# A change to a kernel

A Trainium2 kernel in Tile. Each change is traced through the code before it is run; then its result is given, and at the end why.

## The inputs

From the reference program:

~~~python
D_MODEL = 1024
BATCH = 1
SEQ = 256
DEPTH = 2
CHUNK = 64
Q_BLOCK = 128
ROPE_THETA = 10000.0
RMS_EPS = 1e-6
D_FF = 2816
DA_HEADS = 4
DA_HEAD_DIM = 64
DA_V_DIM = 2 * DA_HEAD_DIM
DA_WIDTH = DA_HEADS * DA_V_DIM
ML_HEADS = 4
ML_QK_DIM = 64
ML_V_DIM = 128
ML_WIDTH = ML_HEADS * ML_V_DIM
ML_CONV = 4
ML_QK_COLS = 2 * ML_HEADS * ML_QK_DIM
MIX_WIDTH = DA_WIDTH + ML_WIDTH
COLS = (DA_HEADS * 2 * DA_HEAD_DIM, DA_HEADS * 2 * DA_HEAD_DIM, DA_WIDTH,
        ML_QK_COLS, ML_WIDTH, ML_WIDTH, 2 * ML_HEADS)
SPLIT_IDX = tuple(int(s) for s in np.cumsum(COLS)[:-1])
IN_COLS = int(sum(COLS))
kernel_name = 'hybrid_diffattn_mlstm_macaron'
_drawn_inputs = setup_inputs
def setup_inputs(seed: int = 0) -> dict:
    key = jax.random.key(seed)
    ks = jax.random.split(key, 13)
    f32 = jnp.float32
    x = jax.random.normal(ks[0], (BATCH, SEQ, D_MODEL), f32)
    ffn_w_in = jax.random.normal(ks[1], (DEPTH, 2, D_MODEL, 2 * D_FF), f32) * D_MODEL ** -0.5
    ffn_w_out = jax.random.normal(ks[2], (DEPTH, 2, D_FF, D_MODEL), f32) * D_FF ** -0.5
    norm_gains = 1.0 + 0.05 * jax.random.normal(ks[3], (DEPTH, 6, D_MODEL), f32)
    mix_w_in = jax.random.normal(ks[4], (DEPTH, D_MODEL, IN_COLS), f32) * D_MODEL ** -0.5
    mix_w_out = jax.random.normal(ks[5], (DEPTH, MIX_WIDTH, D_MODEL), f32) * MIX_WIDTH ** -0.5
    da_lambda = 0.1 * jax.random.normal(ks[6], (DEPTH, 4, DA_HEAD_DIM), f32)
    da_subln_g = 1.0 + 0.05 * jax.random.normal(ks[7], (DEPTH, DA_V_DIM), f32)
    ml_conv_w = jax.random.normal(ks[8], (DEPTH, ML_CONV, ML_QK_COLS), f32) * ML_CONV ** -0.5
    ml_conv_b = 0.01 * jax.random.normal(ks[9], (DEPTH, ML_QK_COLS), f32)
    ml_gate_b = jnp.concatenate([
        0.1 * jax.random.normal(ks[10], (DEPTH, ML_HEADS), f32),
        jax.random.uniform(ks[11], (DEPTH, ML_HEADS), f32, minval=3.0, maxval=6.0)], axis=-1)
    ml_norm_g = 1.0 + 0.05 * jax.random.normal(ks[12], (DEPTH, ML_V_DIM), f32)
    return {'x': x, 'ffn_w_in': ffn_w_in, 'ffn_w_out': ffn_w_out, 'norm_gains': norm_gains,
            'mix_w_in': mix_w_in, 'mix_w_out': mix_w_out, 'da_lambda': da_lambda,
            'da_subln_g': da_subln_g, 'ml_conv_w': ml_conv_w, 'ml_conv_b': ml_conv_b,
            'ml_gate_b': ml_gate_b, 'ml_norm_g': ml_norm_g}
def setup_inputs(seed=0):
    import zlib
    import numpy as np
    out = dict(_drawn_inputs(seed))
    spreads = {}
    factors = {'ml_conv_b': 7.249}
    for name, (base, spread) in spreads.items():
        noise = np.random.default_rng([zlib.crc32(name.encode()), seed]).standard_normal(out[name].shape)
        drawn = base * np.exp(spread * noise) if base else spread * noise
        out[name] = __import__('jax').numpy.asarray(drawn.astype(out[name].dtype))
    for name, factor in factors.items():
        out[name] = (out[name] * factor).astype(out[name].dtype)
    return out
~~~

## The kernel

This version passes the check below. Parts that the changes do not touch are left out, as marked.

~~~python
import math
import numpy as np
import concourse.bass as bass
from concourse import mybir
F32 = mybir.dt.float32
F32R = mybir.dt.float32r
AF = mybir.ActivationFunctionType
ALU = mybir.AluOpType
AX = mybir.AxisListType
PSUM = bass.MemoryType.PSUM
P = 128
D = 1024
S = 256
NT = S // P
L = 2
DFF = 2816
NC_FF = DFF // 256
KT = D // P
CH = 64
EPS = 1e-6
BIG = -1.0e30
PIECES_FFN = 3 * NC_FF
MIX_GROUPS = (1536, 0, 512, 1024, 2048, 2560)
PIECES_MIX = 2 * len(MIX_GROUPS) + 4
PIECES_LAYER = 2 * PIECES_FFN + PIECES_MIX
def _lam_init(l):
    return 0.8 - 0.6 * math.exp(-0.3 * l)
def _pack(inp):
    f32 = np.float32
# ... lines 30 to 33 left out
    w = np.empty((L * PIECES_LAYER, P, 2048), f32)
    def ffn(at, l, f):
        a = w_in[l, f].reshape(2, 4, P, 2, NC_FF, 256)
        a = a.transpose(4, 0, 2, 1, 3, 5).reshape(NC_FF, 2, P, 2048)
        b = w_out[l, f].reshape(NC_FF, 2, P, D).transpose(0, 2, 1, 3).reshape(NC_FF, P, 2048)
        order = [a[0, 0], a[0, 1]]
        for c in range(1, NC_FF):
            order += [a[c, 0], a[c, 1], b[c - 1]]
        for piece in order + [b[NC_FF - 1]]:
            w[at] = piece
            at += 1
    for l in range(L):
        at = l * PIECES_LAYER
        ffn(at, l, 0)
        at += PIECES_FFN
        for n, lo in enumerate(MIX_GROUPS):
# ... lines 50 to 71 left out
    rope = np.stack([np.concatenate([cos, cos], 1), np.concatenate([-sin, sin], 1)])
# ... lines 73 to 75 left out
    first = (np.arange(S) % CH == 0)
    scan = np.stack([np.where(first, 0.0, 1.0), np.where(first, BIG, 0.0)]).astype(f32)
    arrays["ident"] = np.eye(P, dtype=f32)
    arrays["rope"] = np.ascontiguousarray(rope.reshape(2, NT, P, 64).transpose(2, 0, 1, 3).reshape(P, 256))
    arrays["mask"] = mask
    arrays["scan"] = np.ascontiguousarray(np.broadcast_to(scan.reshape(1, 512), (4, 512)))
    return arrays
class _Trunk:
    def __init__(self, tc, a, out, pools):
        self.tc, self.nc, self.a, self.out = tc, tc.nc, a, out
        self.const, self.wr, self.wl, self.wh, self.tr, self.k2, self.k4, self.ded, self.hp, self.sm, self.ps = pools
        self.piece_at = 0
        self.loaded = []
        self.n = 0
        self.turns = []
    def name(self, s):
        self.n += 1
        return f"{s}_{self.n}"
    TAGS = {"kT": ("kT", 1), "kwn": ("kwn", 2), "aT0": ("aT0", 1), "aT1": ("aT1", 1)}
    for _n in ("nat", "ra", "rb", "tmp", "y", "so", "xg"):
        TAGS[_n] = ("ev", 4)
    def t2(self, nm, shape=(P, 512), dt=F32):
        tag, bufs = self.TAGS.get(nm, ("k2", 4))
        return self.k2.tile(list(shape), dt, tag=tag, bufs=bufs, name=self.name(nm))
    def t4(self, nm, shape):
        return self.k4.tile(list(shape), F32, tag="k4", name=self.name(nm))
    def small(self, nm, shape, bufs=None):
        return self.sm.tile(list(shape), F32, tag=nm, name=self.name(nm))
    def bank(self, tag, shape=(P, 512)):
        return self.ps.tile(list(shape), F32, tag=tag, name=self.name(tag))
    def bank_pin(self):
        return self.ps.tile([P, 512], F32, tag="pin", bufs=2, name=self.name("pin"))
    def bank_tr(self, shape=(P, 512)):
        return self.ps.tile(list(shape), F32, tag="ptr", bufs=2, name=self.name("ptr"))
    def bank_bk(self, shape=(P, 512)):
        return self.ps.tile(list(shape), F32, tag="bk", bufs=4, name=self.name("bk"))
    def constants(self):
        nc, a = self.nc, self.a
        def ld(name, shape, src=None, eng=None):
            t = self.const.tile(shape, F32, name="c_" + name)
            (eng or nc.scalar).dma_start(t, a[name] if src is None else src)
            return t
        self.ident = ld("ident", [P, P])
        self.gpre = ld("gpre", [P, L * 3 * KT])
    def constants_mix(self):
        nc, a = self.nc, self.a
        def ld(name, shape, src=None):
            t = self.const.tile(shape, F32, name="c_" + name)
            nc.gpsimd.dma_start(t, a[name] if src is None else src)
            return t
        self.wg = ld("wg", [P, L, KT, 8])
        self.rope = ld("rope", [P, 2, NT, 64])
        self.convw = ld("convw", [P, L, 4, 4])
        self.convb = ld("convb", [P, L, 4])
        self.scan = ld("scan", [4, 2, S])
        self.gda = ld("gda", [P, L, P], a["gda"].partition_broadcast(P))
        self.gml = ld("gml", [P, L, P], a["gml"].partition_broadcast(P))
        self.gateb = ld("gateb", [P, L, 8], a["gateb"].partition_broadcast(P))
        for l in range(L):
            nc.gpsimd.tensor_scalar(self.gda[:, l, :], self.gda[:, l, :], 1.0 - _lam_init(l), None, op0=ALU.mult)
        nc.gpsimd.tensor_scalar(self.gml, self.gml, 0.5, None, op0=ALU.mult)
        self.wgh = self.const.tile([P, L, KT, 8], F32R, name="c_wgh")
        self.wgl = self.const.tile([P, L, KT, 8], F32R, name="c_wgl")
        nc.scalar.activation(self.wgh, self.wg, AF.Copy)
        nc.vector.tensor_tensor(self.wgl, self.wg, self.wgh.bitcast(F32), op=ALU.subtract)
        mraw = self.t2("mraw", (P, P))
        nc.gpsimd.dma_start(mraw, a["mask"])
        self.mask = self.const.tile([P, P], F32R, name="c_mask")
        self.identr = self.const.tile([P, P], F32R, name="c_identr")
        nc.scalar.activation(self.mask, mraw, AF.Copy)
        nc.scalar.activation(self.identr, self.ident, AF.Copy)
        lamv = self.t2("lamv", (P, L, 4, 64))
        nc.gpsimd.dma_start(lamv.rearrange("p l a b -> p l (a b)"), a["lam"].partition_broadcast(P))
        prod = self.t2("lamp", (P, L, 2, 64))
        nc.vector.tensor_tensor(prod, lamv[:, :, 0::2, :], lamv[:, :, 1::2, :], op=ALU.mult)
        sums = self.const.tile([P, L, 2], F32, name="c_lams")
        nc.vector.tensor_reduce(sums, prod, axis=AX.X, op=ALU.add)
        self.lamsum = sums
        self.neglam = self.const.tile([P, L], F32, name="c_neglam")
        self.ones4 = self.const.tile([4, P], F32, name="c_ones4")
        nc.gpsimd.memset(self.ones4, 1.0)
        self.hotp = self.const.tile([4, 2, P], F32, name="c_hotp")
        nc.vector.tensor_copy(self.hotp.rearrange("p a (b d) -> p (a b) d", b=2),
                              self.ident[0:4, 0:4].unsqueeze(2).broadcast_to([4, 4, 64]))
        self.qz = self.ded.tile([P, 2, 2, S], F32, name="qz")
        self.qd = self.ded.tile([P, 2, 2, S], F32, name="qd")
        self.vx = self.ded.tile([P, NT, 4, P + 1], F32, name="vx")
        self.wt = self.ded.tile([P, 2, 512], F32, name="wt")
        nc.gpsimd.memset(self.qz, 0.0)
        nc.gpsimd.memset(self.qd, 0.0)
        nc.gpsimd.memset(self.vx, 1.0)
    def after(self, ins, others):
        for o in others:
            self.tc.add_manual_dep(ins.ins, o.ins.name, mybir.DependencyInfo(
                mybir.DependencyClass.NoSync, mybir.DependencyReason.DATA), reason="turn")
    def piece(self):
        nc, i = self.nc, self.piece_at
        self.piece_at += 1
        raw = self.wr.tile([P, 2, 1024], F32, tag="wr", name=f"wr_{i}")
        nc.sync.dma_start(raw.rearrange("p a b -> p (a b)"), self.a["w"][i])
        parts = []
        for j in range(2):
            lo = self.wl.tile([P, 1024], F32R, tag="wl", name=f"wl_{i}_{j}")
            hi = self.wh.tile([P, 1024], F32R, tag="wh", name=f"wh_{i}_{j}")
            ia = nc.scalar.activation(hi, raw[:, j, :], AF.Copy)
            iv = nc.vector.tensor_tensor(lo, raw[:, j, :], hi.bitcast(F32), op=ALU.subtract)
            if self.turns:
                for oa, ov in self.turns.pop(0):
                    self.after(ia, [oa] if oa else [])
                    self.after(iv, [ov] if ov else [])
            parts.append((hi, lo))
        return parts
    @staticmethod
    def cols(piece, k):
        c = slice((k % 2) * 512, (k % 2) * 512 + 512)
        hi, lo = piece[k // 2]
        return hi[:, c], lo[:, c]
    def mm3(self, ps, xh, xl, wh, wl, start, stop):
        mm = self.nc.tensor.matmul
        mm(ps, xh, wh, start=start, stop=False)
        mm(ps, xh, wl, start=False, stop=False)
        mm(ps, xl, wh, start=False, stop=stop)
    def rsqrt(self, ss, width=1):
        r = self.small(f"rs{width}", (P, width))
        self.nc.gpsimd.tensor_tensor(r, ss, self.half[:, :width], op=ALU.pow)
        return r
    def prenorm(self, t, gi, ops=None):
        nc, x = self.nc, self.x[t]
        halves = []
        for hf in range(2):
            ptr = self.bank_tr((P, 4, P))
            for k in range(4):
                nc.tensor.transpose(ptr[:, k, :], x[:, (4 * hf + k) * P:(4 * hf + k + 1) * P], self.ident)
            xg = self.t2("xg", (P, 4, P))
            gcol = self.gpre[:, gi * KT + 4 * hf:gi * KT + 4 * hf + 4].unsqueeze(2).broadcast_to([P, 4, P])
            nc.vector.tensor_tensor(xg, ptr, gcol, op=ALU.mult)
            th = self.tr.tile([P, 4, P], F32R, tag="th", name=self.name("th"))
            tl = self.tr.tile([P, 4, P], F32R, tag="tl", name=self.name("tl"))
            ia = nc.scalar.activation(th, xg, AF.Copy)
            iv = nc.vector.tensor_tensor(tl, xg, th.bitcast(F32), op=ALU.subtract)
            halves.append((th, tl))
        ss = self.small("ss", (P, 1))
        sq = nc.scalar.activation(self.junk, x, AF.Square, scale=1.0 / 32, accum_out=ss)
        self.after(sq, [ia])
        self.last = (ia, iv)
        nc.vector.tensor_scalar(ss, ss, EPS, None, op0=ALU.add)
        return halves, self.rsqrt(ss)
    def load_gpost(self, gi):
        g = self.const.tile([P, D], F32, tag="gpost", bufs=1, name=self.name("gpost"))
        self.nc.scalar.dma_start(g, self.a["gpost"][gi].partition_broadcast(P))
        return g
    def postnorm(self, t, po, g, half):
        nc, x = self.nc, self.x[t]
        ss = self.small("ssp", (P, 2))
        for hf in range(2):
            nc.scalar.activation(self.junk[:, 0:512], po[hf], AF.Square, scale=1.0 / (16 if half else 32),
                                 accum_out=ss[:, hf:hf + 1])
        s1 = self.small("s1", (P, 1))
        nc.vector.scalar_tensor_tensor(s1, ss[:, 0:1], EPS * (4 if half else 1), ss[:, 1:2],
                                       op0=ALU.add, op1=ALU.add)
        r = self.rsqrt(s1)
        for hf in range(2):
            c = slice(hf * 512, hf * 512 + 512)
            tmp = self.t2("tmp")
            nc.vector.scalar_tensor_tensor(tmp, po[hf], r, g[:, c], op0=ALU.mult, op1=ALU.mult)
            nc.vector.tensor_tensor(x[:, c], x[:, c], tmp, op=ALU.add)
    def ffn_evac(self, t, pin, r):
        nc = self.nc
        sil = self.t2("sil", (P, 256))
        nc.scalar.activation(sil, pin[:, 0:256], AF.Silu, scale=r)
        h = self.t2("h", (P, 256))
        nc.vector.scalar_tensor_tensor(h, pin[:, 256:512], r, sil, op0=ALU.mult, op1=ALU.mult)
        ptr = self.bank_tr((P, 2, P))
        for k in range(2):
            nc.tensor.transpose(ptr[:, k, :], h[:, k * P:(k + 1) * P], self.ident)
        hh = self.hp.tile([P, 2, P], F32R, tag="hh", name=self.name("hh"))
        hl = self.hp.tile([P, 2, P], F32R, tag="hl", name=self.name("hl"))
        nc.scalar.activation(hh, ptr, AF.Copy)
        nc.vector.tensor_tensor(hl, ptr, hh.bitcast(F32), op=ALU.subtract)
        return hh, hl
    def ffn(self, pre, gi_post):
        xT, r = pre
        g = self.load_gpost(gi_post)
        po = [None, None]
        def in_piece(t, kh, pin, w):
            xh, xl = xT[t][kh]
            for k in range(4):
                self.mm3(pin, xh[:, k, :], xl[:, k, :], *self.cols(w, k),
                         start=kh == 0 and k == 0, stop=kh == 1 and k == 3)
        def in_chunk(c):
            w0, w1 = self.piece(), self.piece()
            pins = [self.bank_pin() for _ in range(NT)]
            h = []
            if c == 0:
                for t in range(NT):
                    in_piece(t, 0, pins[t], w0)
                    in_piece(t, 1, pins[t], w1)
            else:
                for w, kh in ((w0, 0), (w1, 1)):
                    for t in range(NT):
                        in_piece(t, kh, pins[t], w)
            for t in range(NT):
                h.append(self.ffn_evac(t, pins[t], r[t]))
            return h
        def out_part(c, t, hf, h, wo, order=(0, 1)):
            hh, hl = h[t]
            for k in range(2):
                self.mm3(po[t][hf], hh[:, k, :], hl[:, k, :], *self.cols(wo, 2 * k + hf),
                         start=c == 0 and k == 0, stop=c == NC_FF - 1 and k == 1)
        pend = []
        for c in range(NC_FF):
            h = in_chunk(c)
            if c:
                pend[-1][2] = self.piece()
            pend.append([c, h, None])
            if c == 1:
                for t in range(NT):
                    po[t] = [self.bank_bk() for _ in range(2)]
            if 1 <= c < NC_FF - 1:
                cc, h, wo = pend.pop(0)
                for t in range(NT):
                    for hf in range(2):
                        out_part(cc, t, hf, h, wo)
        pend[-1][2] = self.piece()
        for t in range(NT):
            for hf in range(2):
                for cc, h, wo in pend:
                    out_part(cc, t, hf, h, wo)
            yield t, po[t], g
    def mixer(self, pre, gi_post):
        gpost = self.load_gpost(gi_post)
        m = _Mixer(self, pre, gi_post // 3)
        pins = m.project(True)
        m.gate_products()
        m.conv_inputs(pins)
        m.conv()
        pins = m.project()
        m.qT = self.t4("qT", (P, 4, S))
        for t in range(NT):
            m.rope(pins[t], t, m.qT, 0.125)
        m.gates()
        m.weighted_qk()
        pins = m.project()
        m.kTa = self.t4("kTa", (P, 4, S))
        for t in range(NT):
            m.rope(pins[t], t, m.kTa, 1.0)
        m.intra_weights()
        pins = m.project()
        m.values_da(pins)
        m.softmax()
        pins = m.project()
        m.values_ml(pins)
        m.attend()
        m.state()
        pins = m.project()
        m.outputs_ml(pins)
        ws = [self.piece() for _ in range(4)]
        po = [[self.bank_bk() for _ in range(2)] for _ in range(NT)]
        def outp(t, part, hf):
            for k in range(4):
                yh, yl = m.yT[t][part]
                self.mm3(po[t][hf], yh[:, k, :], yl[:, k, :], *self.cols(ws[2 * part + k // 2], 2 * (k % 2) + hf),
                         start=part == 0 and k == 0, stop=part == 1 and k == 3)
        for t in range(NT):
            for hf in range(2):
                outp(t, 0, hf)
        for t in range(NT):
            for hf in range(2):
                outp(t, 1, hf)
            yield t, po[t], gpost
    def lambdas(self):
        nc = self.nc
        nc.scalar.activation(self.lamsum, self.lamsum, AF.Exp)
        for i in range(L):
            n = self.neglam[:, i:i + 1]
            nc.vector.tensor_tensor(n, self.lamsum[:, i, 1:2], self.lamsum[:, i, 0:1], op=ALU.subtract)
            nc.vector.tensor_scalar(n, n, -_lam_init(i), None, op0=ALU.add)
class _Mixer:
    def __init__(self, tr, pre, l):
        self.tr, self.l = tr, l
        self.xT, self.r = pre
        self.yT = [[None, None] for _ in range(NT)]
        self.evacs = []
        nc = tr.nc
        self.T, self.mm, self.act = nc.tensor.transpose, nc.tensor.matmul, nc.scalar.activation
        self.stt, self.tt = nc.vector.scalar_tensor_tensor, nc.vector.tensor_tensor
        self.ts = nc.vector.tensor_scalar
    def project(self, first=False):
        tr = self.tr
        if len(self.evacs) >= 2:
            tr.turns = [[], self.evacs[-2], self.evacs[-2], self.evacs[-2]]
        ws = [tr.piece(), tr.piece()]
        self.evacs.append([])
        pins = [tr.bank_pin() for _ in range(NT)]
        for t, kh in ((0, 0), (0, 1), (1, 0), (1, 1)) if first else ((0, 0), (1, 0), (0, 1), (1, 1)):
            xh, xl = self.xT[t][kh]
            for k in range(4):
                tr.mm3(pins[t], xh[:, k, :], xl[:, k, :], *tr.cols(ws[kh], k),
                       start=kh == 0 and k == 0, stop=kh == 1 and k == 3)
        return pins
    def transposed(self, a, tag="ptr"):
        ptr = self.tr.bank_tr((P, 4, P)) if tag == "ptr" else self.tr.bank_bk((P, 4, P))
        for b in range(4):
            self.T(ptr[:, b, :], a[:, b * P:(b + 1) * P], self.tr.ident)
        return ptr
    def hilo(self, ptr):
        th = self.tr.tr.tile([P, 4, P], F32R, tag="th", name=self.tr.name("yh"))
        tl = self.tr.tr.tile([P, 4, P], F32R, tag="tl", name=self.tr.name("yl"))
        self.act(th, ptr, AF.Copy)
        self.tt(tl, ptr, th.bitcast(F32), op=ALU.subtract)
        return th, tl
    def conv_inputs(self, pins):
        tr = self.tr
        self.xpad = tr.t4("xpad", (P, 4, S + 3))
        tr.nc.gpsimd.memset(self.xpad[:, :, 0:3], 0.0)
        for t in range(NT):
            nat = tr.t2("nat")
            with tr.tc.high_priority():
                self.evacs[-1].append((self.act(nat, pins[t], AF.Copy, scale=self.r[t]), None))
            self.act(self.xpad[:, :, 3 + t * P:3 + (t + 1) * P], self.transposed(nat), AF.Copy)
    def conv(self):
        tr, l = self.tr, self.l
        conv = tr.t4("conv", (P, 4, S))
        for b in range(4):
            self.act(conv[:, b, :], self.xpad[:, b, 0:S], AF.Identity, scale=tr.convw[:, l, b, 0:1],
                     bias=tr.convb[:, l, b:b + 1])
            for j in range(1, 4):
                self.stt(conv[:, b, :], self.xpad[:, b, j:j + S], tr.convw[:, l, b, j:j + 1], conv[:, b, :],
                         op0=ALU.mult, op1=ALU.add)
        for hh in range(2):
            rows = slice(hh * 64, hh * 64 + 64)
            self.act(tr.qz[rows, :, hh, :], conv[rows, 0:2, :], AF.Silu)
        self.kT = tr.t2("kT", (P, 2, S))
        self.silu = self.act(self.kT, conv[:, 2:4, :], AF.Silu)
    def gate_products(self):
        tr, l, mm = self.tr, self.l, self.mm
        pgt = tr.bank_bk((8, NT, P))
        for t in range(NT):
            for kt in range(KT):
                xh, xl = (v[:, kt % 4, :] for v in self.xT[t][kt // 4])
                wh, wl = tr.wgh[:, l, kt, :], tr.wgl[:, l, kt, :]
                mm(pgt[:, t, :], wh, xh, start=kt == 0, stop=False)
                mm(pgt[:, t, :], wh, xl, start=False, stop=False)
                mm(pgt[:, t, :], wl, xh, start=False, stop=kt == KT - 1)
        gT = tr.t2("gT", (8, NT, P))
        self.act(gT, pgt, AF.Copy)
        pg = tr.bank_bk((P, NT, 8))
        self.gn = tr.small("gn", (P, NT, 8))
        for t in range(NT):
            self.T(pg[:, t, :], gT[:, t, :], tr.ident[0:8, 0:8])
        for t in range(NT):
            self.stt(self.gn[:, t, :], pg[:, t, :], self.r[t], tr.gateb[:, l, :], op0=ALU.mult, op1=ALU.add)
    def gates(self):
        tr, nc, act, stt, tt, T = self.tr, self.tr.nc, self.act, self.stt, self.tt, self.T
        gn = self.gn
        lg = tr.small("lg", (P, NT, 4))
        act(lg, gn[:, :, 4:8], AF.Abs)
        table = nc.scalar.preload_act_table_set("natural_log_exp_and_others")
        tr.after(table, [self.silu])
        tr.after(act(lg, lg, AF.Exp, scale=-1.0), [table])
        act(lg, lg, AF.Ln, bias=1.0)
        if self.l == 0:
            tr.lambdas()
        stt(lg, gn[:, :, 4:8], 0.0, lg, op0=ALU.min, op1=ALU.subtract)
        ptg = tr.bank_bk((4, 2, S))
        for t in range(NT):
            T(ptg[:, 0, t * P:(t + 1) * P], gn[:, t, 0:4], tr.ident)
            T(ptg[:, 1, t * P:(t + 1) * P], lg[:, t, :], tr.ident)
        gt = tr.t4("gt", (4, 4, S))
        bc, u, cm, M = (gt[:, i, :] for i in range(4))
        nc.vector.tensor_tensor_scan(bc, tr.scan[:, 0, :], ptg[:, 1, :], 0.0, op0=ALU.mult, op1=ALU.add)
        tt(u, ptg[:, 0, :], bc, op=ALU.subtract)
        nc.vector.tensor_tensor_scan(cm, tr.scan[:, 1, :], u, 0.0, op0=ALU.add, op1=ALU.max)
        mp = tr.small("mp", (4, 4))
        nc.vector.memset(mp[:, 0:1], 0.0)
        for c in range(3):
            last = c * CH + CH - 1
            stt(mp[:, c + 1:c + 2], cm[:, last:last + 1], mp[:, c:c + 1], bc[:, last:last + 1],
                op0=ALU.max, op1=ALU.add)
        def c4(ap):
            return ap.rearrange("p (c j) -> p c j", c=4)
        mpb = mp.unsqueeze(2).broadcast_to([4, 4, CH])
        tt(c4(M), c4(cm), mpb, op=ALU.max)
        ex = tr.t4("ex", (4, 3, S))
        tt(c4(ex[:, 0, :]), mpb, c4(M), op=ALU.subtract)
        tt(c4(ex[:, 1, :]), c4(u), c4(M)[:, :, CH - 1:CH].broadcast_to([4, 4, CH]), op=ALU.subtract)
        stt(ex[:, 2, :], bc, -1.0, M, op0=ALU.mult, op1=ALU.subtract)
        act(ex, ex, AF.Exp)
        nc.vector.memset(ex[:, 0, 0:CH], 0.0)
        self.u, self.M, self.ex = u, M, ex
    def weighted_qk(self):
        tr, nc = self.tr, self.tr.nc
        pdb = tr.bank_bk((P, 2, S))
        for pr in range(2):
            self.mm(pdb[:, pr, :], tr.hotp[:, pr, :], self.ex[:, 0, :], start=True, stop=True)
        ptn = tr.bank_bk((P, 2, NT, 4))
        for i in range(2):
            for t in range(NT):
                self.T(ptn[:, i, t, :], self.ex[:, 1 + i, t * P:(t + 1) * P], tr.ident[0:4, 0:4])
        self.wem = tr.small("wem", (P, 2, NT, 4))
        nc.vector.tensor_copy(self.wem, ptn)
        for hh in range(2):
            rows = slice(hh * 64, hh * 64 + 64)
            self.stt(tr.qd[rows, :, hh, :], tr.qz[rows, :, hh, :], 0.125, pdb[rows], op0=ALU.mult, op1=ALU.mult)
        self.dcy = tr.small("dcy", (P, 2, 4))
        nc.vector.tensor_copy(self.dcy, pdb.rearrange("p a (c j) -> p a c j", c=4)[:, :, :, CH - 1])
        ptk = tr.bank_bk((P, NT, 2, P))
        self.kwn = []
        for t in range(NT):
            for pr in range(2):
                self.T(ptk[:, t, pr, :], self.kT[:, pr, t * P:(t + 1) * P], tr.ident)
        for t in range(NT):
            kw = tr.t2("kwn", (P, 4, 64))
            self.tt(kw, ptk[:, t].rearrange("p a (h d) -> p (a h) d", h=2),
                    self.wem[:, 0, t, :].unsqueeze(2).broadcast_to([P, 4, 64]), op=ALU.mult)
            self.kwn.append(kw)
    def intra_weights(self):
        tr, mm = self.tr, self.mm
        hot4 = tr.ident[0:4, 0:4].unsqueeze(2).broadcast_to([4, 4, P])
        for t in range(NT):
# ... lines 496 to 507 left out
            self.stt(tr.wt[:, t, :], pss.rearrange("p h j -> p (h j)"), 0.125, eE, op0=ALU.mult, op1=ALU.mult)
    def rope(self, pin, t, dst, scale):
        tr, stt = self.tr, self.stt
        v = pin.rearrange("p (g d) -> p g d", g=8)
        a, b = tr.t2("ra"), tr.t2("rb")
        a8 = a.rearrange("p (g d) -> p g d", g=8)
        b8 = b.rearrange("p (g d) -> p g d", g=8)
        with tr.tc.high_priority():
            stt(a8, v, self.r[t], tr.rope[:, 0, t, :].unsqueeze(1).broadcast_to([P, 8, 64]),
                op0=ALU.mult, op1=ALU.mult)
            for lo, hi in ((0, 32), (32, 0)):
                sn = tr.rope[:, 1, t, lo:lo + 32].unsqueeze(1).broadcast_to([P, 8, 32])
                last = stt(b8[:, :, lo:lo + 32], v[:, :, hi:hi + 32], self.r[t], sn, op0=ALU.mult, op1=ALU.mult)
            self.evacs[-1].append((None, last))
            self.tt(a, a, b, op=ALU.add)
        self.act(dst[:, :, t * P:(t + 1) * P], self.transposed(a), AF.Copy, scale=scale)
    def values_da(self, pins):
        self.vd = self.tr.t4("vd", (P, NT, 512))
        for t in range(NT):
            with self.tr.tc.high_priority():
                self.evacs[-1].append((self.act(self.vd[:, t, :], pins[t], AF.Copy, scale=self.r[t]), None))
    def softmax(self):
        tr, nc, l = self.tr, self.tr.nc, self.l
        self.lsum = []
        self.aT = [tr.t2("aT0", (P, 1, 4, P)), tr.t2("aT1", (P, 2, 4, P))]
        for t in range(NT):
# ... lines 534 to 538 left out
            for h0 in range(0, 4, nh):
# ... lines 540 to 558 left out
                for h in range(nh):
# ... lines 560 to 563 left out
                    else:
                        ptb = tr.bank_tr((P, 2, P))
                        for kt in range(2):
                            self.T(ptb[:, kt, :], p[:, 0, kt * P:(kt + 1) * P], tr.ident)
                        self.act(self.aT[1][:, :, hd, :], ptb, AF.Copy)
                if t == 0:
                    self.act(self.aT[0][:, 0], pta, AF.Copy)
            self.lsum.append(lsum)
    def attend(self):
        tr, l = self.tr, self.l
        for t in range(NT):
            po = tr.bank_bk((P, 4, P))
            for h in range(4):
                for kt in range(t + 1):
                    self.mm(po[:, h, :], self.aT[t][:, kt, h, :], self.vd[:, kt, h * P:(h + 1) * P],
                            start=kt == 0, stop=kt == t)
            ss = tr.small("ssa", (P, 4))
            for h in range(4):
                self.act(tr.junk[:, 0:P], po[:, h, :], AF.Square, scale=2.0 ** -3.5, accum_out=ss[:, h:h + 1])
            l2 = tr.small("l2", (P, 4))
            self.tt(l2, self.lsum[t][:, 0, :], self.lsum[t][:, 0, :], op=ALU.mult)
            self.stt(ss, l2, EPS, ss, op0=ALU.mult, op1=ALU.add)
            sc = tr.rsqrt(ss, 4)
            y = tr.t2("y")
            for h in range(4):
                self.stt(y[:, h * P:(h + 1) * P], po[:, h, :], sc[:, h:h + 1], tr.gda[:, l, :],
                         op0=ALU.mult, op1=ALU.mult)
            self.yT[t][0] = self.hilo(self.transposed(y))
    def values_ml(self, pins):
        vx = self.tr.vx
        for t in range(NT):
            with self.tr.tc.high_priority():
                self.evacs[-1].append((self.act(vx[:, t, :, 0:P], pins[t].rearrange("p (h e) -> p h e", h=4),
                                                AF.Copy, scale=self.r[t]), None))
    def state(self):
        tr, nc, mm, vx = self.tr, self.tr.nc, self.mm, self.tr.vx
        C = [None]
# ... lines 601 to 615 left out
        self.num = []
        for t in range(NT):
            num = [tr.bank_bk((P, 2, P + 1)) for _ in range(2)]
            for pr in range(2):
                for hh in range(2):
                    h = 2 * pr + hh
                    mm(num[pr][:, hh, :], tr.wt[:, t, h * P:(h + 1) * P], vx[:, t, h, :], start=True, stop=False)
                    if t == 0:
                        mm(num[pr][:, hh, :], tr.qd[:, pr, hh, 0:P], C[1][:, pr, :], start=False, stop=True)
                    else:
                        for c in (2, 3):
                            mm(num[pr][(c - 2) * 64:(c - 1) * 64, hh, :], tr.qd[:, pr, hh, c * CH:(c + 1) * CH],
                               C[c][:, pr, :], start=False, stop=True)
            self.num.append(num)
    def outputs_ml(self, pins):
        tr, l, act, tt = self.tr, self.l, self.act, self.tt
        for t in range(NT):
            num = self.num[t]
            ss = tr.small("ssm", (P, 4))
            dm = tr.small("dm", (P, 4))
            for h in range(4):
                act(tr.junk[:, 0:P], num[h // 2][:, h % 2, 0:P], AF.Square, scale=2.0 ** -3.5,
                    accum_out=ss[:, h:h + 1])
            for pr in range(2):
                act(dm[:, 2 * pr:2 * pr + 2], num[pr][:, :, P], AF.Abs)
            tt(dm, dm, self.wem[:, 1, t, :], op=ALU.max)
            tt(dm, dm, dm, op=ALU.mult)
            self.stt(ss, dm, EPS, ss, op0=ALU.mult, op1=ALU.add)
            self.ts(ss, ss, 1e-37, 1e37, op0=ALU.max, op1=ALU.min)
            sc = tr.rsqrt(ss, 4)
            rh = tr.small("rhalf", (P, 1))
            self.ts(rh, self.r[t], 0.5, None, op0=ALU.mult)
            so = tr.t2("so")
            act(so, pins[t], AF.Tanh, scale=rh)
            so4 = so.rearrange("p (h e) -> p h e", h=4)
            self.stt(so4, so4, 1.0, tr.gml[:, l, :].unsqueeze(1).broadcast_to([P, 4, P]), op0=ALU.add, op1=ALU.mult)
            y = tr.t2("y")
            for h in range(4):
                self.stt(y[:, h * P:(h + 1) * P], num[h // 2][:, h % 2, 0:P], sc[:, h:h + 1], so4[:, h, :],
                         op0=ALU.mult, op1=ALU.mult)
            self.yT[t][1] = self.hilo(self.transposed(y))
def _trunk(tc, a, out, phases=3 * L):
    nc = tc.nc
    import contextlib
    with contextlib.ExitStack() as st:
        def pool(name, bufs, **kw):
            return st.enter_context(tc.tile_pool(name=name, bufs=bufs, **kw))
        pools = (pool("const", 1), pool("wr", 3), pool("wl", 7), pool("wh", 7), pool("tr", 6), pool("k2", 10), pool("k4", 6),
                 pool("ded", 1), pool("hp", 4), pool("sm", 2), pool("ps", 1, space=PSUM))
        tr = _Trunk(tc, a, out, pools)
        tr.x = []
        for t in range(NT):
            xt = tr.const.tile([P, D], F32, name=f"x{t}")
            nc.sync.dma_start(xt, a["x"][t])
            tr.x.append(xt)
        tr.constants()
        tr.junk = tr.const.tile([P, D], mybir.dt.bfloat16, name="c_junk")
        tr.half = tr.const.tile([P, 16], F32, name="c_half")
        nc.gpsimd.memset(tr.half, -0.5)
        xT, r = [], []
        for t in range(NT):
            h, rr = tr.prenorm(t, 0)
            xT.append(h)
            r.append(rr)
        for ph in range(phases):
            if ph == 0:
                tr.constants_mix()
            body = tr.ffn if ph % 3 != 1 else tr.mixer
            nxt = ([], [])
            lasts = []
            for t, po, g in body((xT, r), ph):
                tr.postnorm(t, po, g, ph % 3 != 1)
                if ph + 1 < phases:
                    h, rr = tr.prenorm(t, ph + 1)
                    lasts.append(tr.last)
                    nxt[0].append(h)
                    nxt[1].append(rr)
                else:
                    for hf in range(2):
                        c = slice(hf * 512, hf * 512 + 512)
                        nc.sync.dma_start(out[t][:, c], tr.x[t][:, c])
            xT, r = nxt
            if lasts:
                tr.turns = [[], [], [], lasts[:1]] + [lasts[1:]] * 7
def kernel(**inputs):
    import concourse.bacc as bacc
    import concourse.tile as tile
    from concourse.bass_utils import run_bass_kernel_spmd
    nc = bacc.Bacc("TRN2", target_bir_lowering=False, num_devices=1)
    arrays, aps = {}, {}
    for name, v in _pack(inputs).items():
        arrays[f"in_{name}_dram"] = v
        aps[name] = nc.dram_tensor(f"in_{name}_dram", v.shape, mybir.dt.from_np(v.dtype), kind="ExternalInput").ap()
    out = nc.dram_tensor("out_0_dram", (NT, P, D), F32, kind="ExternalOutput").ap()
    with tile.TileContext(nc, schedule_with_timeline_sim=True) as tc:
        _trunk(tc, aps, out)
    res = run_bass_kernel_spmd(nc, [arrays], core_ids=[0])
    return res.results[0]["out_0_dram"].reshape(1, S, D)
~~~

## The check

Each version is built for the chip and then run in the instruction-level simulator with its race detector on. The run must end, and the outputs must be finite and agree with the reference within bounds. A version can fail by a data race, a semaphore race, a deadlock, NaN or inf, wrong values, a read of memory that it has not written, or a refusal by the build. The simulator fills memory that was never written with NaN and refuses most reads of bytes that still belong to an earlier tile. Tile gives a tile its slot at its first write; tiles of one tag take their slots in the order in which the code first writes them, while other ready work may be reordered; a deadlock over slots is found when the kernel is built.

## Change 1, to the kernel above

~~~diff
--- before.py
+++ after.py
@@ -1,3 +1,4 @@
+import contextlib
 import math
 import numpy as np
 import concourse.bass as bass
@@ -19,6 +20,7 @@
 CH = 64
 EPS = 1e-6
 BIG = -1.0e30
+DEFER = 3
 PIECES_FFN = 3 * NC_FF
 MIX_GROUPS = (1536, 0, 512, 1024, 2048, 2560)
 PIECES_MIX = 2 * len(MIX_GROUPS) + 4
@@ -88,6 +90,8 @@
         self.loaded = []
         self.n = 0
         self.turns = []
+        self.halves = 0
+        self.lend = True
     def name(self, s):
         self.n += 1
         return f"{s}_{self.n}"
@@ -101,6 +105,8 @@
         return self.k4.tile(list(shape), F32, tag="k4", name=self.name(nm))
     def small(self, nm, shape, bufs=None):
         return self.sm.tile(list(shape), F32, tag=nm, name=self.name(nm))
+    def junk_tile(self, n=512):
+        return self.k2.tile([P, n], mybir.dt.bfloat16, tag="junk", bufs=2, name=self.name("junk"))
     def bank(self, tag, shape=(P, 512)):
         return self.ps.tile(list(shape), F32, tag=tag, name=self.name(tag))
     def bank_pin(self):
@@ -175,8 +181,13 @@
         nc.sync.dma_start(raw.rearrange("p a b -> p (a b)"), self.a["w"][i])
         parts = []
         for j in range(2):
-            lo = self.wl.tile([P, 1024], F32R, tag="wl", name=f"wl_{i}_{j}")
-            hi = self.wh.tile([P, 1024], F32R, tag="wh", name=f"wh_{i}_{j}")
+            if self.lend and self.halves % 10 in (2, 5, 8):
+                lo = self.k4.tile([P, 1024], F32R, tag="k4", name=f"wl_{i}_{j}")
+                hi = self.k4.tile([P, 1024], F32R, tag="k4", name=f"wh_{i}_{j}")
+            else:
+                lo = self.wl.tile([P, 1024], F32R, tag="wl", name=f"wl_{i}_{j}")
+                hi = self.wh.tile([P, 1024], F32R, tag="wh", name=f"wh_{i}_{j}")
+            self.halves += 1
             ia = nc.scalar.activation(hi, raw[:, j, :], AF.Copy)
             iv = nc.vector.tensor_tensor(lo, raw[:, j, :], hi.bitcast(F32), op=ALU.subtract)
             if self.turns:
@@ -228,7 +239,7 @@
         nc, x = self.nc, self.x[t]
         ss = self.small("ssp", (P, 2))
         for hf in range(2):
-            nc.scalar.activation(self.junk[:, 0:512], po[hf], AF.Square, scale=1.0 / (16 if half else 32),
+            nc.scalar.activation(self.junk_tile(), po[hf], AF.Square, scale=1.0 / (16 if half else 32),
                                  accum_out=ss[:, hf:hf + 1])
         s1 = self.small("s1", (P, 1))
         nc.vector.scalar_tensor_tensor(s1, ss[:, 0:1], EPS * (4 if half else 1), ss[:, 1:2],
@@ -239,6 +250,45 @@
             tmp = self.t2("tmp")
             nc.vector.scalar_tensor_tensor(tmp, po[hf], r, g[:, c], op0=ALU.mult, op1=ALU.mult)
             nc.vector.tensor_tensor(x[:, c], x[:, c], tmp, op=ALU.add)
+    def run(self, phases):
+        xT, r, last = [], [], []
+        def enter(t, ph):
+            h, rr = self.prenorm(t, ph)
+            xT.append(h)
+            r.append(rr)
+            last.append(self.last)
+        region = contextlib.ExitStack()
+        enter(0, 0)
+        for ph in range(phases):
+            half = ph % 3 != 1
+            now = (xT, r)
+            seen = 0
+            self.turns = [[], [], [], [], last[:1], last[:1]]
+            for step in (self.ffn if half else self.mixer)(now, ph):
+                if step == "second":
+                    enter(1, ph)
+                    self.turns = [last[1:]] * 6
+                elif step == "running":
+                    region.close()
+                    if ph == 0:
+                        self.constants_mix()
+                elif step == "ending":
+                    region.enter_context(self.tc.manual_schedule(engines={mybir.EngineType.PE}))
+                elif step == "next":
+                    if ph + 1 < phases:
+                        xT, r, last = [], [], []
+                        enter(0, ph + 1)
+                    else:
+                        self.store(0)
+                else:
+                    self.postnorm(seen, step[1], step[2], half)
+                    seen += 1
+        region.close()
+        self.store(1)
+    def store(self, t):
+        for hf in range(2):
+            c = slice(hf * 512, hf * 512 + 512)
+            self.nc.sync.dma_start(self.out[t][:, c], self.x[t][:, c])
     def ffn_evac(self, t, pin, r):
         nc = self.nc
         sil = self.t2("sil", (P, 256))
@@ -256,63 +306,99 @@
     def ffn(self, pre, gi_post):
         xT, r = pre
         g = self.load_gpost(gi_post)
-        po = [None, None]
         def in_piece(t, kh, pin, w):
             xh, xl = xT[t][kh]
             for k in range(4):
                 self.mm3(pin, xh[:, k, :], xl[:, k, :], *self.cols(w, k),
                          start=kh == 0 and k == 0, stop=kh == 1 and k == 3)
-        def in_chunk(c):
-            w0, w1 = self.piece(), self.piece()
+        def out_part(c, t, h, wo):
+            hh, hl = h[t]
+            for hf in range(2):
+                for k in range(2):
+                    self.mm3(po[t][hf], hh[:, k, :], hl[:, k, :], *self.cols(wo, 2 * k + hf),
+                             start=c == 0 and k == 0, stop=c == NC_FF - 1 and k == 1)
+        w0 = [self.piece(), self.piece()]
+        w1 = [self.piece()]
+        pa, pa1 = self.bank_pin(), self.bank_pin()
+        in_piece(0, 0, pa, w0[0])
+        in_piece(0, 1, pa, w0[1])
+        in_piece(0, 0, pa1, w1[0])
+        ha = self.ffn_evac(0, pa, r[0])
+        yield "second"
+        pb = self.bank_pin()
+        in_piece(1, 0, pb, w0[0])
+        in_piece(1, 1, pb, w0[1])
+        yield "running"
+        w1.append(self.piece())
+        in_piece(0, 1, pa1, w1[1])
+        hb = self.ffn_evac(1, pb, r[1])
+        pend = [(0, [ha, hb], self.piece())]
+        pb1 = self.bank_pin()
+        ha1 = self.ffn_evac(0, pa1, r[0])
+        in_piece(1, 0, pb1, w1[0])
+        in_piece(1, 1, pb1, w1[1])
+        po = [[self.bank_bk() for _ in range(2)] for _ in range(NT)]
+        for t in range(NT):
+            out_part(0, t, *pend[0][1:])
+        pend = []
+        h = [ha1, self.ffn_evac(1, pb1, r[1])]
+        for c in range(2, NC_FF):
+            ws = [self.piece(), self.piece()]
+            pend.append((c - 1, h, self.piece()))
             pins = [self.bank_pin() for _ in range(NT)]
-            h = []
-            if c == 0:
+            for kh in range(2):
                 for t in range(NT):
-                    in_piece(t, 0, pins[t], w0)
-                    in_piece(t, 1, pins[t], w1)
-            else:
-                for w, kh in ((w0, 0), (w1, 1)):
-                    for t in range(NT):
-                        in_piece(t, kh, pins[t], w)
-            for t in range(NT):
-                h.append(self.ffn_evac(t, pins[t], r[t]))
-            return h
-        def out_part(c, t, hf, h, wo, order=(0, 1)):
-            hh, hl = h[t]
-            for k in range(2):
-                self.mm3(po[t][hf], hh[:, k, :], hl[:, k, :], *self.cols(wo, 2 * k + hf),
-                         start=c == 0 and k == 0, stop=c == NC_FF - 1 and k == 1)
-        pend = []
-        for c in range(NC_FF):
-            h = in_chunk(c)
-            if c:
-                pend[-1][2] = self.piece()
-            pend.append([c, h, None])
-            if c == 1:
+                    in_piece(t, kh, pins[t], ws[kh])
+            if c == NC_FF - 1:
+                break
+            h = [self.ffn_evac(t, pins[t], r[t]) for t in range(NT)]
+            if len(pend) == DEFER - 1:
+                cc, hc, wo = pend.pop(0)
                 for t in range(NT):
-                    po[t] = [self.bank_bk() for _ in range(2)]
-            if 1 <= c < NC_FF - 1:
-                cc, h, wo = pend.pop(0)
-                for t in range(NT):
-                    for hf in range(2):
-                        out_part(cc, t, hf, h, wo)
-        pend[-1][2] = self.piece()
-        for t in range(NT):
-            for hf in range(2):
-                for cc, h, wo in pend:
-                    out_part(cc, t, hf, h, wo)
-            yield t, po[t], g
+                    out_part(cc, t, hc, wo)
+        yield "ending"
+        h = [self.ffn_evac(0, pins[0], r[0]), None]
+        pend.append((c, h, self.piece()))
+        out_part(pend[0][0], 0, *pend[0][1:])
+        h[1] = self.ffn_evac(1, pins[1], r[1])
+        for p in pend[1:]:
+            out_part(p[0], 0, *p[1:])
+        yield "done", po[0], g
+        for p in pend[:-1]:
+            out_part(p[0], 1, *p[1:])
+        yield "next"
+        out_part(pend[-1][0], 1, *pend[-1][1:])
+        yield "done", po[1], g
     def mixer(self, pre, gi_post):
         gpost = self.load_gpost(gi_post)
         m = _Mixer(self, pre, gi_post // 3)
-        pins = m.project(True)
-        m.gate_products()
-        m.conv_inputs(pins)
+        ws = [self.piece(), self.piece()]
+        self.lend = False
+        ws1 = [self.piece()]
+        pins, pins1 = [self.bank_pin()], [self.bank_pin()]
+        m.part(0, 0, pins[0], ws[0])
+        m.part(0, 1, pins[0], ws[1])
+        m.gate_part(0)
+        m.part(0, 0, pins1[0], ws1[0])
+        m.conv_input(0, pins[0])
+        yield "second"
+        pins.append(self.bank_pin())
+        m.part(1, 0, pins[1], ws[0])
+        m.part(1, 1, pins[1], ws[1])
+        m.gate_part(1)
+        yield "running"
+        m.conv_input(1, pins[1])
+        ws1.append(self.piece())
+        pins1.append(self.bank_pin())
+        m.part(0, 1, pins1[0], ws1[1])
+        m.part(1, 0, pins1[1], ws1[0])
+        m.part(1, 1, pins1[1], ws1[1])
+        m.gate_inputs()
         m.conv()
-        pins = m.project()
         m.qT = self.t4("qT", (P, 4, S))
-        for t in range(NT):
-            m.rope(pins[t], t, m.qT, 0.125)
+        m.evacs.append([])
+        for t in range(NT):
+            m.rope(pins1[t], t, m.qT, 0.125)
         m.gates()
         m.weighted_qk()
         pins = m.project()
@@ -336,13 +422,18 @@
                 yh, yl = m.yT[t][part]
                 self.mm3(po[t][hf], yh[:, k, :], yl[:, k, :], *self.cols(ws[2 * part + k // 2], 2 * (k % 2) + hf),
                          start=part == 0 and k == 0, stop=part == 1 and k == 3)
-        for t in range(NT):
+        yield "ending"
+        for part in range(2):
             for hf in range(2):
-                outp(t, 0, hf)
-        for t in range(NT):
-            for hf in range(2):
-                outp(t, 1, hf)
-            yield t, po[t], gpost
+                outp(0, part, hf)
+        yield "done", po[0], gpost
+        for hf in range(2):
+            outp(1, 0, hf)
+        yield "next"
+        for hf in range(2):
+            outp(1, 1, hf)
+        self.lend = True
+        yield "done", po[1], gpost
     def lambdas(self):
         nc = self.nc
         nc.scalar.activation(self.lamsum, self.lamsum, AF.Exp)
@@ -360,18 +451,20 @@
         self.T, self.mm, self.act = nc.tensor.transpose, nc.tensor.matmul, nc.scalar.activation
         self.stt, self.tt = nc.vector.scalar_tensor_tensor, nc.vector.tensor_tensor
         self.ts = nc.vector.tensor_scalar
-    def project(self, first=False):
+    def part(self, t, kh, pin, w):
+        xh, xl = self.xT[t][kh]
+        for k in range(4):
+            self.tr.mm3(pin, xh[:, k, :], xl[:, k, :], *self.tr.cols(w, k),
+                        start=kh == 0 and k == 0, stop=kh == 1 and k == 3)
+    def project(self):
         tr = self.tr
-        if len(self.evacs) >= 2:
-            tr.turns = [[], self.evacs[-2], self.evacs[-2], self.evacs[-2]]
+        tr.turns = [[], self.evacs[-2], self.evacs[-2], self.evacs[-2]]
         ws = [tr.piece(), tr.piece()]
         self.evacs.append([])
         pins = [tr.bank_pin() for _ in range(NT)]
-        for t, kh in ((0, 0), (0, 1), (1, 0), (1, 1)) if first else ((0, 0), (1, 0), (0, 1), (1, 1)):
-            xh, xl = self.xT[t][kh]
-            for k in range(4):
-                tr.mm3(pins[t], xh[:, k, :], xl[:, k, :], *tr.cols(ws[kh], k),
-                       start=kh == 0 and k == 0, stop=kh == 1 and k == 3)
+        for kh in range(2):
+            for t in range(NT):
+                self.part(t, kh, pins[t], ws[kh])
         return pins
     def transposed(self, a, tag="ptr"):
         ptr = self.tr.bank_tr((P, 4, P)) if tag == "ptr" else self.tr.bank_bk((P, 4, P))
@@ -384,15 +477,16 @@
         self.act(th, ptr, AF.Copy)
         self.tt(tl, ptr, th.bitcast(F32), op=ALU.subtract)
         return th, tl
-    def conv_inputs(self, pins):
+    def conv_input(self, t, pin):
         tr = self.tr
-        self.xpad = tr.t4("xpad", (P, 4, S + 3))
-        tr.nc.gpsimd.memset(self.xpad[:, :, 0:3], 0.0)
-        for t in range(NT):
-            nat = tr.t2("nat")
-            with tr.tc.high_priority():
-                self.evacs[-1].append((self.act(nat, pins[t], AF.Copy, scale=self.r[t]), None))
-            self.act(self.xpad[:, :, 3 + t * P:3 + (t + 1) * P], self.transposed(nat), AF.Copy)
+        if t == 0:
+            self.xpad = tr.t4("xpad", (P, 4, S + 3))
+            tr.nc.gpsimd.memset(self.xpad[:, :, 0:3], 0.0)
+            self.evacs.append([])
+        nat = tr.t2("nat")
+        with tr.tc.high_priority():
+            self.evacs[-1].append((self.act(nat, pin, AF.Copy, scale=self.r[t]), None))
+        self.act(self.xpad[:, :, 3 + t * P:3 + (t + 1) * P], self.transposed(nat), AF.Copy)
     def conv(self):
         tr, l = self.tr, self.l
         conv = tr.t4("conv", (P, 4, S))
@@ -407,18 +501,20 @@
             self.act(tr.qz[rows, :, hh, :], conv[rows, 0:2, :], AF.Silu)
         self.kT = tr.t2("kT", (P, 2, S))
         self.silu = self.act(self.kT, conv[:, 2:4, :], AF.Silu)
-    def gate_products(self):
+    def gate_part(self, t):
         tr, l, mm = self.tr, self.l, self.mm
-        pgt = tr.bank_bk((8, NT, P))
-        for t in range(NT):
-            for kt in range(KT):
-                xh, xl = (v[:, kt % 4, :] for v in self.xT[t][kt // 4])
-                wh, wl = tr.wgh[:, l, kt, :], tr.wgl[:, l, kt, :]
-                mm(pgt[:, t, :], wh, xh, start=kt == 0, stop=False)
-                mm(pgt[:, t, :], wh, xl, start=False, stop=False)
-                mm(pgt[:, t, :], wl, xh, start=False, stop=kt == KT - 1)
+        if t == 0:
+            self.pgt = tr.bank_bk((8, NT, P))
+        for kt in range(KT):
+            xh, xl = (v[:, kt % 4, :] for v in self.xT[t][kt // 4])
+            wh, wl = tr.wgh[:, l, kt, :], tr.wgl[:, l, kt, :]
+            mm(self.pgt[:, t, :], wh, xh, start=kt == 0, stop=False)
+            mm(self.pgt[:, t, :], wh, xl, start=False, stop=False)
+            mm(self.pgt[:, t, :], wl, xh, start=False, stop=kt == KT - 1)
+    def gate_inputs(self):
+        tr, l = self.tr, self.l
         gT = tr.t2("gT", (8, NT, P))
-        self.act(gT, pgt, AF.Copy)
+        self.act(gT, self.pgt, AF.Copy)
         pg = tr.bank_bk((P, NT, 8))
         self.gn = tr.small("gn", (P, NT, 8))
         for t in range(NT):
@@ -579,7 +675,7 @@
                             start=kt == 0, stop=kt == t)
             ss = tr.small("ssa", (P, 4))
             for h in range(4):
-                self.act(tr.junk[:, 0:P], po[:, h, :], AF.Square, scale=2.0 ** -3.5, accum_out=ss[:, h:h + 1])
+                self.act(tr.junk_tile(P), po[:, h, :], AF.Square, scale=2.0 ** -3.5, accum_out=ss[:, h:h + 1])
             l2 = tr.small("l2", (P, 4))
             self.tt(l2, self.lsum[t][:, 0, :], self.lsum[t][:, 0, :], op=ALU.mult)
             self.stt(ss, l2, EPS, ss, op0=ALU.mult, op1=ALU.add)
@@ -634,7 +730,7 @@
             ss = tr.small("ssm", (P, 4))
             dm = tr.small("dm", (P, 4))
             for h in range(4):
-                act(tr.junk[:, 0:P], num[h // 2][:, h % 2, 0:P], AF.Square, scale=2.0 ** -3.5,
+                act(tr.junk_tile(P), num[h // 2][:, h % 2, 0:P], AF.Square, scale=2.0 ** -3.5,
                     accum_out=ss[:, h:h + 1])
             for pr in range(2):
                 act(dm[:, 2 * pr:2 * pr + 2], num[pr][:, :, P], AF.Abs)
@@ -656,7 +752,6 @@
             self.yT[t][1] = self.hilo(self.transposed(y))
 def _trunk(tc, a, out, phases=3 * L):
     nc = tc.nc
-    import contextlib
     with contextlib.ExitStack() as st:
         def pool(name, bufs, **kw):
             return st.enter_context(tc.tile_pool(name=name, bufs=bufs, **kw))
@@ -672,31 +767,7 @@
         tr.junk = tr.const.tile([P, D], mybir.dt.bfloat16, name="c_junk")
         tr.half = tr.const.tile([P, 16], F32, name="c_half")
         nc.gpsimd.memset(tr.half, -0.5)
-        xT, r = [], []
-        for t in range(NT):
-            h, rr = tr.prenorm(t, 0)
-            xT.append(h)
-            r.append(rr)
-        for ph in range(phases):
-            if ph == 0:
-                tr.constants_mix()
-            body = tr.ffn if ph % 3 != 1 else tr.mixer
-            nxt = ([], [])
-            lasts = []
-            for t, po, g in body((xT, r), ph):
-                tr.postnorm(t, po, g, ph % 3 != 1)
-                if ph + 1 < phases:
-                    h, rr = tr.prenorm(t, ph + 1)
-                    lasts.append(tr.last)
-                    nxt[0].append(h)
-                    nxt[1].append(rr)
-                else:
-                    for hf in range(2):
-                        c = slice(hf * 512, hf * 512 + 512)
-                        nc.sync.dma_start(out[t][:, c], tr.x[t][:, c])
-            xT, r = nxt
-            if lasts:
-                tr.turns = [[], [], [], lasts[:1]] + [lasts[1:]] * 7
+        tr.run(phases)
 def kernel(**inputs):
     import concourse.bacc as bacc
     import concourse.tile as tile
~~~

### Trace

1. The diff, in order.
- Header: `DEFER = 3`, the counter `halves`, the flag `lend`.
- `junk_tile`: new k2-pool tag "junk", 2 slots of at most 1024 bytes. It replaces `self.junk` as the Square output in `postnorm`, `attend` and `outputs_ml`.
- `piece`: while `lend` holds, halves with index % 10 in (2, 5, 8) take two "k4" slots instead of one "wl" and one "wh".
- `run`: drives both generators, rewrites `turns`, and opens `manual_schedule(engines={PE})` at "ending", closing it at "running".
- `ffn`: `pa`, `pa1`, `pb`, `pb1` on tag "pin", and output products deferred.
- `mixer`: split by token; the final products are reordered; `lend` is off from after the first two pieces to the end.
- `_Mixer`: `part`, `conv_input`, `gate_part`, `gate_inputs`. `_trunk` now calls `tr.run`.
- Partly left out: `_pack`, `intra_weights`, `softmax`, `state`. Nothing is assumed about them.

2. Does space still fit? In bytes per partition: wr 24576, wl 28672, wh 28672, tr 24576, k2 pool 26624 (k2 8192, ev 8192, kT 2048, kwn 2048, aT0 2048, aT1 4096), junk 2048, k4 6 x 4144 = 24864, ded 16416, hp 8192, const 24568. The sum is 209208. The printed small tags add 624, or about 1.1 KiB if each is rounded to 32. The Trainium skill's SBUF page gives about 208 KiB usable, 212992 bytes. The printed tags leave over 2 KiB. A lent half is 4096 bytes, under the 4144 of `xpad`, so k4 does not grow. No refusal shows here.

3. Do the weights arrive in packed order? Packed: a00, a01, a10, a11, b0, a20, a21, b1, ..., b9, b10. New: `w0` takes two, `w1` a10 then a11, `pend` b0. Trip c=2 takes a20, a21, b1; trip c=10 takes a10_0, a10_1, b9; "ending" takes b10. They match.

4. Is each output chunk summed once? Chunk 0 runs with `start`. At c=2 `pend` has length 1, so no pop. At c=3 it is [1, 2] and pops 1; at c=9 it is [7, 8] and pops 7. At c=10 it becomes [8, 9], then [8, 9, 10], and chunk 10 carries `stop`. All eleven appear for both t, and each (t, hf) owns its bank, so no `first_mm` clears another group's bits.

5. Do the "hh" slots (4) cover three pending chunks? At the end 8 and 9 hold four. `ffn_evac(0)` for chunk 10 puts transposes into "ptr" first; its `hh` write waits for a slot, while PE goes on to `out_part(8, 0)`, which frees one. The t=1 evacuation gets a slot from `out_part(9, 0)`, or at latest from `out_part(8, 1)`; its only reader, `out_part(10, 1)`, is later still. This closes.

6. Pins: `pa`, `pa1` fill both banks; `pb` follows the evacuation of `pa`; `pb1` follows those of `pa1` and `pb` in code. In the mixer `pins1[0]` is likewise filled while `pins[1]` waits for `conv_input(0)`. No pin tile waits on a later one.

7. Do the lists survive? `enter` reads `xT`, `r`, `last` through the closure, so "next" redirects it, while the running generator keeps the old list objects, to which `enter(1, ph)` appended. `turns` has six entries, matching the six halves before "second". `postnorm(1)` is emitted before the next `load_gpost`, so the single gpost slot has its readers in place. The `wgh` reads start in phase 1, after `constants_mix` in phase 0.

8. Lending in `ffn`: the oldest pending output piece through the newest, b8, a10_0, a10_1, b9, b10, span ten halves, exactly 7 on wl/wh and 3 on k4. This fits even without any release.

9. Lending into the mixer: the first four halves put one or two pairs in k4, at most four slots. `xpad` takes a fifth, and `conv` comes after every reader of those halves in code. This closes too.

10. The mixer's end. `ws = [self.piece() for _ in range(4)]` makes eight halves with `lend` False, so all eight ask for "wl" and "wh", whose pools hold 7 each. Is the eighth needed before one of the first seven is free?

11. Number the halves 0 to 7. `self.cols(ws[2 * part + k // 2], 2 * (k % 2) + hf)` maps part 0, k=0..3 to halves 0, 1, 2, 3 and part 1, k=0..3 to halves 4, 5, 6, 7, for either hf.
- Old order: part 0 for both t, then part 1. Halves 0 to 3 were finished before half 7 was read, so seven slots sufficed.
- New order: `for part in range(2): for hf in range(2): outp(0, part, hf)`, then "done", then `outp(1, 0, hf)`.
- `outp(0, 1, 0)` with k=3 reads half 7. Halves 0 to 3 still have readers in `outp(1, 0, hf)`, halves 4 to 6 in both part 1 products. Eight tiles are live at once.

12. Could the scheduler bring `outp(1, 0, hf)` forward? Its bank `po[1]` and its operand `yT[1][0]` are independent, so a free PE order could escape. But `yield "ending"` sits directly before these products, and `run` enters `self.tc.manual_schedule(engines={mybir.EngineType.PE})` there. By its name and argument this keeps PE in traced order until the next "running". Then PE reaches `outp(0, 1, 0)` at k=3 and waits for half 7. Half 7's first write waits for a wl and a wh slot. The first slots to be freed, those of halves 0 to 3, wait for `outp(1, 0, hf)`, later on PE. The circle is closed.

13. Do leftovers change this? Earlier halves of tags wl/wh can only occupy slots, and k4 is not offered while `lend` is False. `self.lend = True` comes only after `outp(1, 1)`. The excess is one tile on each tag regardless of timing.

14. Weighing. Chunk order, sums, pins, hh slots and printed space close. The mixer's ending needs 8 of 7 slots under a fixed PE order, independent of timing, and slot cycles are found when the kernel is built, before any value is computed. The remaining doubt is whether the region leaves PE some freedom. The forecast is a deadlock at the build, in the first mixer.

Verdict before the run: it deadlocks (chance of passing: 7 in 100).

### Result

The version deadlocked.

~~~text
DeadlockException: Deadlock detected!
Tile gpost_369_2823 (needed by I-2824, InstDMACopy from kernel.py::236) is waiting for a slot of tag 'gpost' of pool 'const' (bufs=1); all of that tag's slots are held by gpost_185_1651.
Tile wr_51_2845 (needed by I-2846, InstDMACopy from kernel.py::181) is waiting for a slot of tag 'wr' of pool 'wr' (bufs=3); all of that tag's slots are held by wr_48_2654, wr_49_2825, wr_50_2835.
Tile wh_48_1_2661 (needed by I-2662, InstActivation from kernel.py::191) is waiting for a slot of tag 'wh' of pool 'wh' (bufs=7); all of that tag's slots are held by wh_45_0_2627, wh_45_1_2631, wh_46_0_2637, wh_46_1_2641, wh_47_0_2647, wh_47_1_2651, wh_48_0_2657.
If the tiles on a line above must be live at the same time, raise bufs= for their tag or give some of them another tag.
  line 781, in kernel: with tile.TileContext(nc, schedule_with_timeline_sim=True) as tc:
~~~

## Trying a fix

Steps 10 to 12 found this: `wh_48_1_2661` is half 7, and the seven `wh` holders, `wh_45_0_2627` to `wh_48_0_2657`, are halves 0 to 6. A repair must finish halves 0 to 3 for both tokens before any part 1 product, without another buffer.

~~~diff
--- before.py
+++ after.py
@@ -424,13 +424,13 @@
                          start=part == 0 and k == 0, stop=part == 1 and k == 3)
         yield "ending"
-        for part in range(2):
+        for t in range(NT):
             for hf in range(2):
-                outp(0, part, hf)
+                outp(t, 0, hf)
+        for hf in range(2):
+            outp(0, 1, hf)
         yield "done", po[0], gpost
-        for hf in range(2):
-            outp(1, 0, hf)
+        outp(1, 1, 0)
         yield "next"
-        for hf in range(2):
-            outp(1, 1, hf)
+        outp(1, 1, 1)
         self.lend = True
         yield "done", po[1], gpost
~~~

Halves 0 to 3 now have their last readers in `outp(1, 0, 1)`, ahead of `outp(0, 1, 0)`, so half 7 finds a freed slot under the fixed PE order. Each `po` bank keeps its own start and stop, first writes keep their order, and space is unchanged. The next `gpost` and `wr` waits should clear with it. The risk is a later fault, hidden so far, in the lent halves or at the next phase boundary. Chance of passing: 80 in 100.

The patched version passed the check.

The run confirms that the reordered ending clears the deadlock and that outputs pass; the patched version was not run on a chip. The patch cures the fault. It gives up finishing token 0 before token 1's part 0. The try's "must finish halves 0 to 3" is too strong: one freed slot on each tag before half 7's read suffices. The place of `outp(1, 1, 0)` before "next" was not tested alone.

## Why change 1 failed

Tiles of one tag take slots at their first writes, and a slot comes free only after the last use of its holder. When an engine's order is fixed and a read on it waits for a tile that needs a slot, the last use of at least one holder must not stand behind that read. The first half is the stated rule for slots; the fixed order comes from the region opened at "ending". Before the change, part 0 ran for both tokens ahead of part 1.

On a chip. The build stops while the instructions are being ordered, so no program exists and nothing reaches a chip.

The trace in hindsight. Steps 10 to 13 decided it, and they hold.

Step 9 is false in "one or two pairs in k4" and "`xpad` takes a fifth". The first four halves have indices 66 to 69 and 230 to 233, each with one lent residue, so there is one pair and `xpad` is the third request.

Step 12 inferred the meaning of `manual_schedule` from its name. Both runs agree with a fixed PE order, though the message does not name PE. The space sum in step 2 left the left-out parts open; the patched version, with the same pools, settles that the build finds room.

To carry over. When a change moves the last reader of a tile later on an engine whose order is fixed, take each read in that order. Count the tile that it reads together with the tiles of the same tag written earlier whose last use is not ahead of that read, and compare the count with the slots of the tag. Where a flag chooses the tag, as `lend` does, use its value at the point where the tile is requested.
